# A change to a kernel

A Trainium2 kernel in raw Bass. Each change is traced through the code before it is run; then its result is given, and at the end why.

## The inputs

From the reference program:

~~~python
D_MODEL = 1024
BATCH = 1
SEQ = 256
DEPTH = 1
HEAD_DIM = 64
DIFF_WIDTH = D_MODEL // 2
DIFF_V_DIM = 2 * HEAD_DIM
N_DIFF_HEADS = DIFF_WIDTH // DIFF_V_DIM
MOBA_WIDTH = D_MODEL - DIFF_WIDTH
N_MOBA_HEADS = MOBA_WIDTH // HEAD_DIM
MIX_WIDTH = DIFF_WIDTH + MOBA_WIDTH
DQ_COLS = N_DIFF_HEADS * 2 * HEAD_DIM
DK_COLS = N_DIFF_HEADS * 2 * HEAD_DIM
DV_COLS = N_DIFF_HEADS * DIFF_V_DIM
MQ_COLS = N_MOBA_HEADS * HEAD_DIM
MK_COLS = N_MOBA_HEADS * HEAD_DIM
MV_COLS = N_MOBA_HEADS * HEAD_DIM
IN_WIDTH = DQ_COLS + DK_COLS + DV_COLS + MQ_COLS + MK_COLS + MV_COLS
Q_BLOCK = 128
MOBA_Q_BLOCK = 64
MOBA_BLOCK = 256
MOBA_TOPK = 3
N_BUCKETS = 32
MAX_DISTANCE = 128
N_BIAS_HEADS = N_DIFF_HEADS + N_MOBA_HEADS
N_GROUPS = 4
EXPERTS_PER_GROUP = 8
N_EXPERTS = N_GROUPS * EXPERTS_PER_GROUP
EXPERT_TOPK = 2
EXPERT_FF = D_MODEL // 2
EPS = 1e-6
NEG = -1e30
kernel_name = "hymba_diff_moba_hmoe_block"
_drawn_inputs = setup_inputs
def setup_inputs(seed: int = 0) -> dict:
    key = jax.random.key(seed)
    ks = jax.random.split(key, 24)
    f32 = jnp.float32
    nrm = lambda k, shape, s: jax.random.normal(k, shape, f32) * s
    gain = lambda k, shape: 1.0 + 0.05 * jax.random.normal(k, shape, f32)
    d = D_MODEL
    return {
        "x": nrm(ks[0], (BATCH, SEQ, d), 1.0),
        "c": nrm(ks[1], (BATCH, d), 1.0),
        "w_ada": nrm(ks[2], (DEPTH, d, 6 * d), 0.5 * d ** -0.5),
        "b_ada": nrm(ks[3], (DEPTH, 6 * d), 0.01),
        "pre_mix_gain": gain(ks[4], (DEPTH, d)),
        "post_mix_gain": gain(ks[5], (DEPTH, d)),
        "pre_ffn_gain": gain(ks[6], (DEPTH, d)),
        "post_ffn_gain": gain(ks[7], (DEPTH, d)),
        "w_in": nrm(ks[8], (DEPTH, d, IN_WIDTH), d ** -0.5),
        "lambda_q1": nrm(ks[9], (DEPTH, HEAD_DIM), 0.1),
        "lambda_k1": nrm(ks[10], (DEPTH, HEAD_DIM), 0.1),
        "lambda_q2": nrm(ks[11], (DEPTH, HEAD_DIM), 0.1),
        "lambda_k2": nrm(ks[12], (DEPTH, HEAD_DIM), 0.1),
        "diff_head_gain": gain(ks[13], (DEPTH, DIFF_V_DIM)),
        "w_out": nrm(ks[14], (DEPTH, MIX_WIDTH, d), MIX_WIDTH ** -0.5),
        "rel_bias": nrm(ks[15], (N_BUCKETS, N_BIAS_HEADS), 0.5),
        "w_group": nrm(ks[16], (DEPTH, d, N_GROUPS), d ** -0.5),
        "b_group": nrm(ks[17], (DEPTH, N_GROUPS), 0.01),
        "w_expert": nrm(ks[18], (DEPTH, d, N_EXPERTS), d ** -0.5),
        "b_expert": nrm(ks[19], (DEPTH, N_EXPERTS), 0.01),
        "w_gate": nrm(ks[20], (DEPTH, N_EXPERTS, d, EXPERT_FF), d ** -0.5),
        "w_up": nrm(ks[21], (DEPTH, N_EXPERTS, d, EXPERT_FF), d ** -0.5),
        "w_down": nrm(ks[22], (DEPTH, N_EXPERTS, EXPERT_FF, d), EXPERT_FF ** -0.5),
    }
def setup_inputs(seed=0):
    import zlib
    import numpy as np
    out = dict(_drawn_inputs(seed))
    spreads = {}
    factors = {'post_ffn_gain': 4.15,
     'lambda_q1': 8.0,
     'lambda_k1': 2.767,
     'b_group': 3.262,
     'b_expert': 2.959}
    for name, (base, spread) in spreads.items():
        noise = np.random.default_rng([zlib.crc32(name.encode()), seed]).standard_normal(out[name].shape)
        drawn = base * np.exp(spread * noise) if base else spread * noise
        out[name] = jnp.asarray(drawn.astype(out[name].dtype))
    for name, factor in factors.items():
        out[name] = (out[name] * factor).astype(out[name].dtype)
    return out
~~~

## The kernel

This version passes the check below. Parts that the changes do not touch are left out, as marked.

~~~python
import math
from contextlib import ExitStack
import concourse.bass as bass
from concourse import mybir
P = 128
SEQ, D = 256, 1024
TT = SEQ // P
DC = D // P
HEAD = 64
N_DIFF, N_MOBA = 4, 8
N_BIAS = N_DIFF + N_MOBA
PAIRS = N_DIFF + N_MOBA // 2
N_BUCKETS, MAX_DISTANCE = 32, 128
N_GROUPS, PER_GROUP = 4, 8
N_EXPERTS = N_GROUPS * PER_GROUP
FF = D // 2
FC = FF // P
EPS, NEG = 1e-6, -1e30
# ... lines 19 to 22 left out
UPE = 6
SPLITS = 4
SLOTS = 64
# ... lines 26 to 39 left out
UNIT_AT = {u: n for n, u in enumerate(UNITS)}
ADA_ORDER = [u for u in UNITS if u[0] == "ada"]
# ... lines 42 to 59 left out
def build(nc, x, c, w_ada, b_ada, pre_mix_gain, post_mix_gain, pre_ffn_gain, post_ffn_gain, w_in,
# ... lines 61 to 63 left out
    ALU, ACT, AX = mybir.AluOpType, mybir.ActivationFunctionType, mybir.AxisListType
    ctx = ExitStack()
    with ctx:
        def sb(name, shape, dt=f32, at=ctx):
            return at.enter_context(nc.sbuf_tensor(name, shape, dt))
        def sem(name):
            return ctx.enter_context(nc.semaphore(name))
        W, WL = [], []
        for slot in range(RING):
            with nc.sbuf_tensor(f"W{slot}", [P, UW], f32) as w:
                W.append(w)
            WL.append(sb(f"WL{slot}", [P, UW], f32r))
        X = sb("X", [P, TT, D])
        with nc.sbuf_tensor("Hn", [P, TT, D], f32) as h:
            Hn = h
        HnL = sb("HnL", [P, UW], f32r)
        G2 = sb("G2", [P, D])
        ident = sb("ident", [P, P])
        ones = sb("ones", [P, P])
        ident16 = sb("ident16", [P, P], bf16)
        stack2 = sb("stack2", [P, SLOTS])
        before = sb("before", [P, P])
        slot_no = sb("slot_no", [P, 2 * SLOTS])
        num32 = sb("num32", [P, TT, N_EXPERTS])
        gcols = sb("gcols", [P, DC])
        scol = sb("scol", [P, DC])
        shcol = sb("shcol", [P, DC])
        cS = sb("cS", [P, DC])
        st = sb("st", [P, 64])
        epsb = sb("epsb", [P, 1])
        hgain = sb("hgain", [P, 1])
# ... lines 95 to 114 stand in the diff
        cR, gainR = PT[0:DC, 1, 0:P], PT[0:DC, 1, P:2 * P]
        scaleR, shiftR = PT[0:DC, 1, 2 * P:3 * P], PT[0:DC, 0, 2 * P:3 * P]
# ... lines 117 to 122 stand in the diff
        GU = sb("GU", [P, 2 * FF])
        XT = sb("XT", [P, DC, 2, SLOTS], f32r)
        SG = sb("SG", [P, FC * SLOTS])
        HID = sb("HID", [P, FC, SLOTS])
        HT = sb("HT", [P, FC, 2, SLOTS], f32r)
# ... lines 128 to 134 stand in the diff
        PS = ctx.enter_context(nc.psum_tensor("PS", [P, 8, 512], f32))
        OUT = PS[:, 0:4, :].rearrange("p (t n) f -> p t (n f)", t=TT)
        ACC = PS[:, 4:8, :].rearrange("p (t n) f -> p t (n f)", t=TT)
        line_dram = nc.dram_tensor("line_dram", [N_BIAS, 3 * P], f32).ap()
        unit_in = [sem(f"unit_in{s}") for s in range(RING)]
        spare_in = sem("spare_in")
        ada_used, first_used, win_used = sem("ada_used"), sem("first_used"), sem("win_used")
        first_in = [sem(f"first_in{n}") for n in range(DC)]
        c_mm, gain_mm, gcol_ready, scale_mm, scale_ready, shift_mm, shift_ready, hT_act, hT_dve = (
            sem(n) for n in ("c_mm", "gain_mm", "gcol_ready", "scale_mm", "scale_ready", "shift_mm", "shift_ready", "hT_act", "hT_dve"))
        xT_mm = sem("xT_mm")
        c_in, x_in, ada_b_in, ada_b_rest, pre_gain_in, gain_in, tab_in, lam_in = (
            sem(n) for n in ("c_in", "x_in", "ada_b_in", "ada_b_rest", "pre_gain_in", "gain_in", "tab_in", "lam_in"))
        router_in, hgain_in, line_out, toe_in = (sem(n) for n in ("router_in", "hgain_in", "line_out", "toe_in"))
        mod_zero, rest_zero, consts, table_set, pool_step = (sem(n) for n in ("mod_zero", "rest_zero", "consts", "table_set", "pool_step"))
        c_silu, mod_mm, mod_row = (sem(n) for n in ("c_silu", "mod_mm", "mod_row"))
        stat_sq, stat_std, stat_inv = sem("stat_sq"), sem("stat_std"), sem("stat_inv")
        h_ready, hT_mm, hT_ready = sem("h_ready"), sem("hT_mm"), sem("hT_ready")
        proj_ready, lam_sum, lam_exp, lam_ready = (sem(n) for n in ("proj_ready", "lam_sum", "lam_exp", "lam_ready"))
        score_mm, score_read, negmax, exp_ready, prob_ready = (sem(n) for n in ("score_mm", "score_read", "negmax", "exp_ready", "prob_ready"))
        pt_mm, pt_ready, pv_mm, y_ready = (sem(n) for n in ("pt_mm", "pt_ready", "pv_mm", "y_ready"))
        sq_mm, rms_ready, inv_rms, diag_ready, rms_mm, ydiff_ready = (
# ... lines 157 to 162 stand in the diff
            sem(n) for n in ("onehot_ready", "prep_mm", "gather_mm", "scatT_ready", "xt_ready"))
        gu_read, gt_mm, silu_ready, hid_step, hid_ready = (
            sem(n) for n in ("gu_read", "gt_mm", "silu_ready", "hid_step", "hid_ready"))
        zero_ready, xh_ready, part_ready, rest_ready, h3_ready = (
            sem(n) for n in ("zero_ready", "xh_ready", "part_ready", "rest_ready", "h3_ready"))
        yh_ready, yl_ready, scat_mm = sem("yh_ready"), sem("yl_ready"), sem("scat_mm")
        gu_half, down_half, yh_half, yl_half = sem("gu_half"), sem("down_half"), sem("yh_half"), sem("yl_half")
        cur_ready, pass_shift, final_row, stored = sem("cur_ready"), sem("pass_shift"), sem("final_row"), sem("stored")
        final_scaled = sem("final_scaled")
        gained, warm = sem("gained"), sem("warm")
# ... lines 173 to 194 left out
        def more_passes(eng, most, one_pass, p=1):
# ... lines 196 to 230 left out
        def _(sp):
# ... lines 232 to 260 left out
            def stream(p):
                first = N_EXPERTS * p * UPE
# ... lines 263 to 285 left out
            for part in range(2 * TT):
                t, cols = part // 2, slice(part % 2 * 512, part % 2 * 512 + 512)
# ... lines 288 to 291 left out
        def _(pool):
            def on_all(row, n):
                return bass.AP(row.tensor, row.offset, [[0, P], [1, n]])
# ... lines 295 to 305 left out
            nc.gpsimd.memset(MOD[:, 2 * D:], 0.0).then_inc(rest_zero, 1)
            nc.gpsimd.memset(line[:], NEG).then_inc(pool_step, 1)
            pool.wait_ge(pool_step, 2)
            pool.wait_ge(tab_in, 16)
            spread = buckets()
            for lo, hi, b in spread:
                nc.gpsimd.tensor_scalar(line[:, P - 1 + lo:P + hi], ones[0:N_BIAS, 0:1].to_broadcast([N_BIAS, hi - lo + 1]),
                                        tabT[:, b:b + 1], None, ALU.mult).then_inc(table_set, 1)
            pool.wait_ge(table_set, len(spread))
            pool.dma_start(line_dram, line[:]).then_inc(line_out, 16)
            pool.wait_ge(line_out, 16)
            pool.wait_ge(unit_in[slot_of(UNIT_AT["win", 2, 1])], 16 * uses_of(UNIT_AT["win", 2, 1]))
# ... lines 318 to 325 stand in the diff
                pool.dma_start(brow[:, 0:N_GROUPS], b_group).then_inc(router_in, 16)
                pool.dma_start(brow[:, N_GROUPS:], b_expert).then_inc(router_in, 16)
# ... lines 328 to 333 stand in the diff
                                    st[:, 56:56 + n].rearrange("p (n o) -> p n o", o=1).to_broadcast([P, n, P]),
# ... lines 335 to 368 stand in the diff
                        n = experts_before(i, odd, p)
                        pool.wait_ge(prep_mm, n - 1)
                        prepare(i * 2 + odd, odd, i * 2 + (odd + 1 + at), n)
            all_passes(pool, one_pass)
        @block.scalar
        def _(act):
            def broadcast(row, n):
                return bass.AP(row.tensor, row.offset, [[0, P], [1, n]])
# ... lines 377 to 389 left out
            def root_mean(n, source, squares):
                nc.scalar.activation(squares, source, ACT.Square, accum_out=st[:, n:n + 1]).then_inc(stat_sq, 1)
                act.wait_ge(stat_sq, n + 1)
                nc.scalar.activation(st[:, n:n + 1], st[:, n:n + 1], ACT.Sqrt, bias=epsb[:], scale=1.0 / D).then_inc(stat_std, 1)
# ... lines 394 to 402 left out
            for chunk in (0, 2):
# ... lines 404 to 406 left out
                for k in (2 * chunk, 2 * chunk + 1):
                    nc.scalar.activation(hT[:, k, :], PS[:, 4 + chunk, (k % 2) * SEQ:(k % 2 + 1) * SEQ], ACT.Identity,
                                         bias=shcol[:, k:k + 1], scale=scol[:, k:k + 1]).then_inc(hT_act, 1)
# ... lines 410 to 463 left out
            for g in range(N_DIFF, PAIRS):
# ... lines 465 to 469 left out
                if g == 4:
                    act.wait_ge(sq_mm, 1)
                    nc.scalar.activation(st[:, 56:64], PS[:, 7, 0:N_DIFF * TT], ACT.Sqrt, bias=epsb[:],
                                         scale=1.0 / (2 * HEAD)).then_inc(rms_ready, 1)
                part = g - 2
                act.wait_ge(mod_mm, part - 1)
                into = MOD[:, part * D:(part + 1) * D]
                if part == 4:
                    nc.scalar.activation(into, PS[:, 0:2, :].rearrange("p b f -> p (b f)"), ACT.Identity,
                                         bias=ones[:, 0:1]).then_inc(mod_row, 1)
                else:
                    nc.scalar.copy(into, PS[:, 0:2, :].rearrange("p b f -> p (b f)")).then_inc(mod_row, 1)
                outputs(g)
            nc.scalar.activation(st[:, 14:15], epsb[:], ACT.Sqrt).then_inc(warm, 1)
            act.wait_ge(pv_mm, PAIRS)
            act.wait_ge(gained, 3)
            for u in range(SPLITS):
                act.wait_ge(unit_in[ring_slot(0, u)], 16 * uses_of(BASE + u))
                nc.scalar.copy(WH[:, u, :], W[ring_slot(0, u)][:]).then_inc(hi_ready, 1)
            def h2_transposed(t):
                for g in (2 * t, 2 * t + 1):
# ... lines 491 to 513 stand in the diff
                if p:
                    act.wait_ge(scat_mm, N_EXPERTS * p)
                def split_high(i, odd, u):
                    if ahead(i, odd, u, p):
# ... lines 518 to 522 left out
                    source = Hn[:].rearrange("p t f -> p (t f)") if is_spare(i, odd, u, p) else W[ring_slot(odd, u)][:]
                    nc.scalar.copy(WH[:, (UPE * odd + u) % SPLITS, :], source).then_inc(hi_ready, 1)
# ... lines 525 to 552 left out
                def pair(i):
                    for odd in (0, 1):
                        n = experts_before(i, odd, p)
                        turn = turn_in_pass(i, odd)
# ... lines 557 to 590 left out
        def _(dve):
            steps = [0]
            def link(ins):
                steps[0] += 1
                ins.then_inc(dve_step, 1)
                dve.wait_ge(dve_step, steps[0])
# ... lines 597 to 622 left out
            def inverse(n):
                dve.wait_ge(stat_std, n + 1)
                nc.vector.reciprocal(st[:, 48 + n:49 + n], st[:, n:n + 1]).then_inc(stat_inv, 1)
# ... lines 626 to 656 left out
            def scores(g):
# ... lines 658 to 661 left out
                for t, cols, j in ((0, slice(0, P), slice(P - 1, None, -1)), (1, slice(P, 3 * P), slice(2 * P - 1, None, -1))):
                    if g < N_DIFF:
                        bias = toe[:, g:g + 1, j].to_broadcast([P, 2, cols.stop - cols.start])
                    else:
                        h = N_DIFF + 2 * (g - N_DIFF)
                        bias = toe[:, h:h + 2, j]
# ... lines 668 to 707 left out
            nc.vector.reciprocal(st[:, 56:64], st[:, 56:64]).then_inc(inv_rms, 1)
            def scale_diff(half):
                dve.wait_ge(rms_mm, half + 1)
                yd = qkT[:, 2 * half:2 * half + 2, :].rearrange("p h t -> p (h t)")
                nc.vector.scalar_tensor_tensor(yd, yd, hgain[:], PS[:, 7, :], ALU.mult, ALU.mult).then_inc(ydiff_ready, 1)
# ... lines 713 to 716 left out
            probabilities(7)
            scale_diff(1)
            for u in range(SPLITS):
# ... lines 720 to 777 stand in the diff
            link(nc.vector.tensor_scalar(t1, d, 1.0, None, ALU.add))
# ... lines 779 to 802 stand in the diff
                        return
                    n = units_before(i, odd, p, u)
                    dve.wait_ge(hi_ready, n + 1)
                    source, low = W[ring_slot(odd, u)][:], WL[ring_slot(odd, u)][:]
                    if is_spare(i, odd, u, p):
                        source, low = Hn[:].rearrange("p t f -> p (t f)"), HnL[:]
                    nc.vector.tensor_tensor(low, source,
                                            WH[:, (UPE * odd + u) % SPLITS, :].bitcast(f32), ALU.subtract).then_inc(lo_ready, 1)
                def output_low(buf, done):
                    dve.wait_ge(yh_ready, done)
                    nc.vector.scalar_tensor_tensor(YL[:], PS[:, 2:4, :].rearrange("p b f -> p (b f)"), gcol[:, buf:buf + 1],
                                                   YH[:].bitcast(f32), ALU.mult, ALU.subtract).then_inc(yl_ready, 1)
                def last_output(half, done):
                    cols = slice(half * FF, (half + 1) * FF)
# ... lines 817 to 834 left out
                def pair(i):
                    for odd in (0, 1):
                        n = experts_before(i, odd, p)
                        turn = turn_in_pass(i, odd)
# ... lines 839 to 855 left out
            most = most_tokens(dve)
# ... lines 857 to 871 left out
        def _(pe):
# ... lines 873 to 882 left out
            def column(out, rows, gate):
                pe.wait_ge(gate, 16)
                return nc.tensor.matmul(out, rows, ident[0:DC, 0:DC], start=True, stop=True)
            column(PS[:, 0, 0:DC], cR, c_in).then_inc(c_mm, 1)
            column(PS[:, 1, 0:DC], gainR, pre_gain_in).then_inc(gain_mm, 1)
            def transpose_h(t, before_h, bank):
                pe.wait_ge(h_ready, before_h + t + 1)
                for half in range(2):
                    for k in range(4):
                        last = nc.tensor.transpose(PS[:, bank + 2 * t + half, k * P:(k + 1) * P],
                                                   Hn[:, t, (4 * half + k) * P:(4 * half + k + 1) * P], ident[:])
                    last.then_inc(hT_mm, 1)
            def add_rows(out, part, k):
                return nc.tensor.matmul(out, MOD[:, part * D + k * P:part * D + (k + 1) * P], ones[:, 0:1],
                                        start=False, stop=True, skip_group_check=True)
# ... lines 898 to 1051 left out
            def project_out(t, rows, begin, end):
# ... lines 1053 to 1058 left out
                if end:
                    last.then_inc(out_mm, 1)
            pe.wait_ge(ydiff_ready, 2)
            pe.wait_ge(score_read, 2 * PAIRS)
            project_out(1, [0, 1, 2, 3], True, False)
            weigh_values(7)
            pe.wait_ge(mod_row, 4)
# ... lines 1066 to 1089 stand in the diff
            pe.wait_ge(placed, 1)
# ... lines 1091 to 1097 stand in the diff
                        for t in range(TT):
                            for part in range(3):
                                last = nc.tensor.matmul(PS[:, 2, k * SLOTS:(k + 1) * SLOTS], H3[:, part, t, k * P:(k + 1) * P],
                                                        OH[:, buf, t, 0:SLOTS], start=(t == 0 and part == 0),
                                                        stop=(t == TT - 1 and part == 2))
                    last.then_inc(gather_mm, 1)
                def transpose_gate_up(n, blocks=range(2 * FC)):
                    pe.wait_ge(gu_read, n + 1)
                    for q in blocks:
                        last = nc.tensor.matmul(PS[:, 0, q * SLOTS:(q + 1) * SLOTS], GU[:, q * P:(q + 1) * P], stack2[:],
# ... lines 1108 to 1119 stand in the diff
                        pe.wait_ge(ready, n + 1)
                        for t in range(TT):
                            for half in range(2):
                                last = nc.tensor.matmul(PS[:, 4 + 2 * t + half, :], ST[:, buf, t * P:(t + 1) * P],
# ... lines 1124 to 1126 left out
                def unit(n, at, spare, outs):
                    for high in (True, False):
                        pe.wait_ge(hi_ready if high else lo_ready, n + 1)
                        w = WH[:, at % SPLITS, :] if high else (HnL if spare else WL[ring_slot(0, at)])[:]
# ... lines 1131 to 1140 left out
                def last_down(n):
                    pe.wait_ge(hid_ready, n + 1)
                    for half in range(2):
                        for u in (4, 5):
                            for high in (True, False):
                                pe.wait_ge(hi_ready if high else lo_ready, n * UPE + u + 1)
                                w = WH[:, (UPE + u) % SPLITS, :] if high else WL[ring_slot(0, UPE + u)][:]
                                for kk in range(2):
                                    k = 2 * (u - 4) + kk
                                    at = kk * D + half * FF
# ... lines 1151 to 1155 left out
                def last_scatter(n):
                    for half in range(2):
                        for y, ready, part in ((YH, yh_ready, yh_half), (YL, yl_ready, yl_half)):
                            if half == 0:
                                pe.wait_ge(part, p + 1)
                            else:
                                pe.wait_ge(ready, n + 1)
                            for t in range(TT):
                                last = nc.tensor.matmul(PS[:, 4 + 2 * t + half, :], ST[:, 1, t * P:(t + 1) * P],
                                                        y[:, half * FF:(half + 1) * FF],
                                                        start=False, stop=True, skip_group_check=True)
# ... lines 1167 to 1174 stand in the diff
                            k = 4 * (u % 2) + q
                            return (u // 2, XT[:, k, :, :].rearrange("p a s -> p (a s)"),
                                    k == 0 and high, k == DC - 1 and not high)
# ... lines 1178 to 1186 left out
                def pair(i):
                    for odd in (0, 1):
                        n = experts_before(i, odd, p)
                        turn = turn_in_pass(i, odd)
# ... lines 1191 to 1226 left out
~~~

## The check

Each version is built for the chip and then run in the instruction-level simulator with its race detector on. The run must end, and the outputs must be finite and agree with the reference within bounds. A version can fail by a data race, a semaphore race, a deadlock, NaN or inf, wrong values, a read of memory that it has not written, or a refusal by the build. The simulator fills memory that was never written with NaN and refuses most reads of bytes that still belong to an earlier tile.

## Change 1, to the kernel above

~~~diff
--- before.py
+++ after.py
@@ -95,20 +95,27 @@
         wr = sb("wr", [P, DC, N_GROUPS + N_EXPERTS])
         brow = sb("brow", [1, N_GROUPS + N_EXPERTS])
         LE = N_EXPERTS + 1
-        PG = sb("PG", [P, LE, 2, TT])
+        PG = sb("PG", [P, LE, 4, TT])
         posm = PG[:, :, 0, :].rearrange("p e t -> p t e")
-        gates = PG[:, :, 1, :].rearrange("p e t -> p t e")
-        cur = sb("cur", [P, 2, 2, TT])
+        def gates(part):
+            return PG[:, 0:N_EXPERTS, 1 + part, :].rearrange("p e t -> p t e")
+        cur = sb("cur", [P, 2, TT])
+        cur16 = sb("cur16", [P, 2, 3, TT], bf16)
+        gate16 = sb("gate16", [P, TT, N_EXPERTS], bf16)
         maxcnt = sb("maxcnt", [1, 1], i32)
         rt = sb("rt", [P, 10, TT, N_EXPERTS])
         logits = sb("logits", [P, TT, N_GROUPS + N_EXPERTS])
+        row_part = sb("row_part", [P, N_GROUPS + N_EXPERTS])
+        before16 = sb("before16", [P, P], bf16)
+        ones16 = sb("ones16", [P, P], bf16)
+        m16 = sb("m16", [P, TT, N_EXPERTS], bf16)
         early = ExitStack()
         toe = sb("toe", [P, N_BIAS, SEQ], at=early)
         S = sb("S", [P, 2, 2, 3 * P], at=early)
         PT = sb("PT", [P, 2, 3 * P], at=early)
         tabT = sb("tabT", [N_BIAS, N_BUCKETS], at=early)
         line = sb("line", [N_BIAS, 3 * P], at=early)
-        gain = sb("gain", [P, 3, D], at=early)
+        gain = sb("gain", [P, 2, D], at=early)
         qkT = sb("qkT", [P, 16, SEQ], at=early)
         hT = sb("hT", [P, DC, SEQ], at=early)
         MOD = sb("MOD", [P, 6 * D], at=early)
@@ -117,6 +124,7 @@
         lams = PT[:, 0, 0:4 * HEAD].rearrange("p (n d) -> p n d", n=4)
         early.close()
         sq = MOD[:, 0:D]
+        colR = hT[0:DC, 0, :].rearrange("k (a p) -> k a p", p=P)
         diag = MOD[:, D:2 * D].rearrange("p (n q) -> p n q", n=N_DIFF * TT)
         WH = sb("WH", [P, SPLITS, UW], f32r)
         H3 = sb("H3", [P, 3, TT, D], bf16)
@@ -128,7 +136,6 @@
         YH = sb("YH", [P, D], f32r)
         YL = sb("YL", [P, D], f32r)
         OH = sb("OH", [P, 2, TT, 2 * SLOTS], bf16)
-        OG = sb("OG", [P, 2, TT, 2 * SLOTS])
         ST = sb("ST", [P, 2, SEQ], f32r)
         gcol = sb("gcol", [P, 2])
         junk = W[0][:, 0:D]
@@ -157,6 +164,10 @@
             sem(n) for n in ("sq_mm", "rms_ready", "inv_rms", "diag_ready", "rms_mm", "ydiff_ready"))
         out_mm, x2_ready, logit_mm, dve_step = (sem(n) for n in ("out_mm", "x2_ready", "logit_mm", "dve_step"))
         group_sub, group_exp, pair_sub, pair_exp = (sem(n) for n in ("group_sub", "group_exp", "pair_sub", "pair_exp"))
+        y_sq, y_scaled, stat_sum, col_in, col_mm, red_ready, row_mm, row_ready = (
+            sem(n) for n in ("y_sq", "y_scaled", "stat_sum", "col_in", "col_mm", "red_ready", "row_mm", "row_ready"))
+        cast_ready, h2_ready, first_onehot, gates_ready, pg_filled = (
+            sem(n) for n in ("cast_ready", "h2_ready", "first_onehot", "gates_ready", "pg_filled"))
         routed, pos_mm, placed = (sem(n) for n in ("routed", "pos_mm", "placed"))
         hi_ready, lo_ready, split_used = sem("hi_ready"), sem("lo_ready"), sem("split_used")
         onehot_ready, prep_mm, gather_mm, scatT_ready, xt_ready = (
@@ -318,8 +329,8 @@
             pool.dma_start(toe[:], bass.AP(line_dram.tensor, 0, [[1, P], [3 * P, N_BIAS], [1, SEQ]])).then_inc(toe_in, 16)
             pool.wait_ge(unit_in[slot_of(UNIT_AT["win", 3, 1])], 16 * uses_of(UNIT_AT["win", 3, 1]))
             with nc.allow_non_contiguous_dma(reason="router columns"):
-                pool.dma_start(gain[:, 1, :], on_all(post_mix_gain, D)).then_inc(gain_in, 16)
-                pool.dma_start(gain[:, 2, :], on_all(pre_ffn_gain, D)).then_inc(gain_in, 16)
+                pool.dma_start(gain[:, 0, :], on_all(post_mix_gain, D)).then_inc(gain_in, 16)
+                pool.dma_start(gain[:, 1, :], on_all(pre_ffn_gain, D)).then_inc(gain_in, 16)
                 pool.dma_start(G2[:], on_all(post_ffn_gain, D)).then_inc(gain_in, 16)
                 pool.dma_start(wr[:, :, 0:N_GROUPS], w_group[0].rearrange("(k p) n -> p k n", p=P)).then_inc(router_in, 16)
                 pool.dma_start(wr[:, :, N_GROUPS:], w_expert[0].rearrange("(k p) n -> p k n", p=P)).then_inc(router_in, 16)
@@ -328,6 +339,11 @@
             pool.wait_ge(consts, 2)
             nc.gpsimd.tensor_copy(ident16[:], ident[:]).then_inc(consts, 1)
             nc.gpsimd.tensor_tensor(stack2[:], ident[:, 0:SLOTS], ident[:, SLOTS:P], ALU.add).then_inc(consts, 1)
+            nc.gpsimd.tensor_copy(before16[:], before[:]).then_inc(consts, 1)
+            nc.gpsimd.tensor_copy(ones16[:], ones[:]).then_inc(consts, 1)
+            nc.gpsimd.memset(PG[:], -1.0).then_inc(pool_step, 1)
+            pool.wait_ge(pool_step, 3)
+            nc.gpsimd.memset(PG[:, :, 1:4, :], 0.0).then_inc(pg_filled, 1)
             pool.wait_ge(inv_rms, 1)
             n = N_DIFF * TT
             nc.gpsimd.tensor_tensor(diag, ident[:].rearrange("p (o q) -> p o q", o=1).to_broadcast([P, n, P]),
@@ -335,34 +351,45 @@
                                     ALU.mult).then_inc(diag_ready, 1)
             pool.wait_ge(gain_in, 48)
             pool.wait_ge(mod_row, 1)
-            nc.gpsimd.tensor_tensor(MOD[:, 2 * D:3 * D], MOD[:, 2 * D:3 * D], gain[:, 1, :], ALU.mult).then_inc(gained, 1)
+            nc.gpsimd.tensor_tensor(MOD[:, 2 * D:3 * D], MOD[:, 2 * D:3 * D], gain[:, 0, :], ALU.mult).then_inc(gained, 1)
             pool.wait_ge(mod_row, 3)
-            nc.gpsimd.tensor_tensor(MOD[:, 4 * D:5 * D], MOD[:, 4 * D:5 * D], gain[:, 2, :], ALU.mult).then_inc(gained, 1)
+            nc.gpsimd.tensor_tensor(MOD[:, 4 * D:5 * D], MOD[:, 4 * D:5 * D], gain[:, 1, :], ALU.mult).then_inc(gained, 1)
+            pool.wait_ge(gained, 2)
+            for part in range(2):
+                pool.dma_start(colR[:, part, :], MOD[0:1, (3 + part) * D:(4 + part) * D].rearrange("o (k p) -> o k p", p=P)).then_inc(col_in, 16)
             pool.wait_ge(mod_row, 4)
             nc.gpsimd.tensor_tensor(G2[:], G2[:], MOD[:, 5 * D:], ALU.mult).then_inc(gained, 1)
             def column(e, buf):
-                nc.gpsimd.tensor_copy(cur[:, buf, :, :], PG[:, bass.ds(e, 1), :, :].rearrange("p e a t -> p (e a) t")).then_inc(cur_ready, 1)
+                nc.gpsimd.tensor_copy(cur[:, buf, :], PG[:, bass.ds(e, 1), 0, :].rearrange("p e t -> p (e t)")).then_inc(cur_ready, 1)
             def prepare(e, buf, m, n):
                 pool.wait_ge(cur_ready, m)
                 if not isinstance(n, int) or n:
-                    pool.wait_ge(onehot_ready, n * (2 * TT))
+                    pool.wait_ge(onehot_ready, n * (TT + 1))
                 column(e + 1, 1 - buf)
                 for t in range(TT):
-                    nc.gpsimd.tensor_scalar(OH[:, buf, t, :], slot_no[:], cur[:, buf, 0, t:t + 1], None,
+                    nc.gpsimd.tensor_scalar(OH[:, buf, t, :], slot_no[:], cur[:, buf, t:t + 1], None,
                                             ALU.is_equal).then_inc(onehot_ready, 1)
-                for t in range(TT):
-                    nc.gpsimd.tensor_scalar(OG[:, buf, t, :], slot_no[:], cur[:, buf, 0, t:t + 1],
-                                            cur[:, buf, 1, t:t + 1], ALU.is_equal, ALU.mult).then_inc(onehot_ready, 1)
+                nc.gpsimd.tensor_copy(cur16[:, buf, :, :], PG[:, bass.ds(e, 1), 1:4, :].rearrange("p e a t -> p (e a) t")).then_inc(onehot_ready, 1)
             def one_pass(p):
                 at = (N_EXPERTS + 1) * p
                 if p == 0:
+                    pool.wait_ge(cast_ready, 1)
+                    nc.gpsimd.tensor_tensor(Hn[:, 0, :], Hn[:, 0, :], H3[:, 0, 0, :], ALU.subtract).then_inc(rest_ready, 1)
+                    pool.wait_ge(cast_ready, 2)
+                    pool.wait_ge(rest_ready, 1)
+                    nc.gpsimd.tensor_tensor(H3[:, 2, 0, :], Hn[:, 0, :], H3[:, 1, 0, :], ALU.subtract).then_inc(h3_ready, 1)
+                    pool.wait_ge(part_ready, 1)
+                    nc.gpsimd.tensor_tensor(Hn[:, 1, :], Hn[:, 1, :], H3[:, 0, 1, :], ALU.subtract).then_inc(rest_ready, 1)
                     pool.wait_ge(placed, 1)
+                    nc.gpsimd.tensor_copy(cur[:, 1, :], PG[:, 1, 0, :]).then_inc(cur_ready, 2)
+                    pool.wait_ge(gates_ready, 1)
+                    nc.gpsimd.tensor_copy(cur16[:, 0, :, :], PG[:, 0, 1:4, :]).then_inc(onehot_ready, TT + 1)
                 else:
                     pool.wait_ge(pass_shift, p)
                     pool.wait_ge(prep_mm, N_EXPERTS * p)
                     pool.wait_ge(cur_ready, at)
-                column(0, 0)
-                prepare(0, 0, at + 1, N_EXPERTS * p)
+                    column(0, 0)
+                    prepare(0, 0, at + 1, N_EXPERTS * p)
                 prepare(1, 1, at + 2, N_EXPERTS * p + 1)
                 with pool.Fori(1, N_EXPERTS // 2) as i:
                     for odd in (0, 1):
@@ -491,23 +518,28 @@
                     act.wait_ge(hT_mm, g + 1)
                     nc.scalar.copy(hT[:, 4 * (g % 2):4 * (g % 2) + 4, t * P:(t + 1) * P],
                                    PS[:, 4 + g, :].rearrange("p (k t) -> p k t", k=4)).then_inc(hT_ready, 1)
+            def root(n):
+                nc.scalar.activation(st[:, n:n + 1], st[:, n:n + 1], ACT.Sqrt, bias=epsb[:], scale=1.0 / D).then_inc(stat_std, 1)
             for t in range(TT):
                 act.wait_ge(out_mm, t + 1)
-                root_mean(2 + 2 * t, OUT[:, t, :], sq)
+                nc.scalar.activation(sq[:, 0:FF], OUT[:, t, 0:FF], ACT.Square, accum_out=st[:, 16 + 2 * t:17 + 2 * t]).then_inc(y_sq, 1)
+                act.wait_ge(y_scaled, t + 1)
+                nc.scalar.activation(sq[:, FF:D], OUT[:, t, FF:D], ACT.Square, accum_out=st[:, 17 + 2 * t:18 + 2 * t]).then_inc(stat_sq, 1)
+                act.wait_ge(stat_sum, t + 1)
+                root(2 + 2 * t)
                 if t:
                     h2_transposed(0)
-                act.wait_ge(x2_ready, t + 1)
+                    h2_transposed(1)
+                act.wait_ge(x2_ready, 2 * t + 2)
                 root_mean(3 + 2 * t, X[:, t, :], sq)
-            h2_transposed(1)
-            for part in range(2):
-                for t in range(TT):
-                    if part:
-                        act.wait_ge(rest_ready, t + 1)
-                    nc.scalar.copy(H3[:, part, t, :], Hn[:, t, :]).then_inc(part_ready, 1)
-            act.wait_ge(group_sub, 1)
+            act.wait_ge(h2_ready, TT)
+            nc.scalar.copy(H3[:, 0, 1, :], Hn[:, 1, :]).then_inc(part_ready, 1)
+            act.wait_ge(group_sub, TT)
             nc.scalar.activation(rt[:, 0, :, 0:N_GROUPS], rt[:, 0, :, 0:N_GROUPS], ACT.Exp).then_inc(group_exp, 1)
-            act.wait_ge(pair_sub, 1)
+            act.wait_ge(pair_sub, TT)
             nc.scalar.activation(st[:, 44:46], st[:, 44:46], ACT.Exp).then_inc(pair_exp, 1)
+            act.wait_ge(rest_ready, TT)
+            nc.scalar.copy(H3[:, 1, 1, :], Hn[:, 1, :]).then_inc(part_ready, 1)
             nc.scalar.activation(st[:, 15:16], epsb[:], ACT.Silu).then_inc(warm, 1)
             act.wait_ge(pos_mm, 1)
             def one_pass(p):
@@ -720,58 +752,109 @@
                 dve.wait_ge(hi_ready, u + 1)
                 nc.vector.tensor_tensor(WL[ring_slot(0, u)][:], W[ring_slot(0, u)][:], WH[:, u, :].bitcast(f32),
                                         ALU.subtract).then_inc(lo_ready, 1)
-            dve.wait_ge(gained, 3)
-            for t in range(TT):
+            dve.wait_ge(col_mm, 1)
+            dve.wait_ge(router_in, 64)
+            both = wr[:].rearrange("p k n -> p (k n)")
+            weighed = rt[:].rearrange("p a t n -> p (a t n)")[:, 0:DC * (N_GROUPS + N_EXPERTS)]
+            link(nc.vector.tensor_copy(shcol[:], PS[:, 7, 0:DC]))
+            link(nc.vector.tensor_copy(scol[:], PS[:, 7, DC:2 * DC]))
+            def on_rows(col):
+                return col.rearrange("p (k o) -> p k o", o=1).to_broadcast([P, DC, N_GROUPS + N_EXPERTS])
+            link(nc.vector.tensor_tensor(weighed.rearrange("p (k n) -> p k n", k=DC), wr[:], on_rows(shcol[:]), ALU.mult))
+            nc.vector.tensor_reduce(row_part[:], weighed.rearrange("p (k n) -> p n k", k=DC), AX.X, ALU.add).then_inc(red_ready, 1)
+            nc.vector.tensor_tensor(wr[:], wr[:], on_rows(scol[:]), ALU.mult).then_inc(red_ready, 1)
+            num4 = num32[:, 0, 0:N_GROUPS]
+            num = num32[:, 0, :]
+            def scale_rows(t):
+                dve.wait_ge(out_mm, t + 1)
+                nc.vector.tensor_tensor(Hn[:, t, FF:D], OUT[:, t, FF:D], MOD[:, 2 * D + FF:3 * D], ALU.mult).then_inc(y_scaled, 1)
+                dve.wait_ge(y_sq, t + 1)
+                link(nc.vector.tensor_tensor(Hn[:, t, 0:FF], OUT[:, t, 0:FF], MOD[:, 2 * D:2 * D + FF], ALU.mult))
+                dve.wait_ge(stat_sq, 3 + 2 * t)
+                nc.vector.tensor_tensor(st[:, 2 + 2 * t:3 + 2 * t], st[:, 16 + 2 * t:17 + 2 * t], st[:, 17 + 2 * t:18 + 2 * t],
+                                        ALU.add).then_inc(stat_sum, 1)
+            def add_rows(t):
                 n = 2 + 2 * t
-                dve.wait_ge(stat_sq, n + 1)
-                link(nc.vector.tensor_tensor(Hn[:, t, :], OUT[:, t, :], MOD[:, 2 * D:3 * D], ALU.mult))
                 inverse(n)
                 dve.wait_ge(stat_inv, n + 1)
-                nc.vector.scalar_tensor_tensor(X[:, t, :], Hn[:, t, :], st[:, 48 + n:49 + n], X[:, t, :],
-                                               ALU.mult, ALU.add).then_inc(x2_ready, 1)
-                dve.wait_ge(x2_ready, t + 1)
+                dve.wait_ge(y_scaled, t + 1)
+                for half in range(2):
+                    cols = slice(half * FF, (half + 1) * FF)
+                    nc.vector.scalar_tensor_tensor(X[:, t, cols], Hn[:, t, cols], st[:, 48 + n:49 + n], X[:, t, cols],
+                                                   ALU.mult, ALU.add).then_inc(x2_ready, 1)
+            def modulate_rows(t):
+                dve.wait_ge(x2_ready, 2 * t + 2)
                 link(nc.vector.tensor_tensor(Hn[:, t, :], X[:, t, :], MOD[:, 4 * D:5 * D], ALU.mult))
-                inverse(n + 1)
-                dve.wait_ge(stat_inv, n + 2)
-                nc.vector.scalar_tensor_tensor(Hn[:, t, :], Hn[:, t, :], st[:, 49 + n:50 + n], MOD[:, 3 * D:4 * D],
-                                               ALU.mult, ALU.add).then_inc(h_ready, 1)
+            def shift_rows(t):
+                n = 3 + 2 * t
+                inverse(n)
+                dve.wait_ge(stat_inv, n + 1)
+                nc.vector.scalar_tensor_tensor(Hn[:, t, :], Hn[:, t, :], st[:, 48 + n:49 + n], MOD[:, 3 * D:4 * D],
+                                               ALU.mult, ALU.add).then_inc(h2_ready, 1)
+            def route(t):
+                def one(k):
+                    return st[:, k + t:k + t + 1]
+                gm, m1, m2, first, d = one(32), one(36), one(38), one(46), one(44)
+                R = [rt[:, k, t, :] for k in range(10)]
+                G, E = logits[:, t, 0:N_GROUPS], logits[:, t, N_GROUPS:]
+                def first_of(vals, most, scratch, numbers):
+                    link(nc.vector.scalar_tensor_tensor(scratch, vals, most, numbers, ALU.is_equal, ALU.mult))
+                    link(nc.vector.tensor_reduce(first, scratch, AX.X, ALU.min))
+                dve.wait_ge(logit_mm, t + 1)
+                link(nc.vector.scalar_tensor_tensor(logits[:, t, :], PS[:, t, 0:N_GROUPS + N_EXPERTS], st[:, 51 + 2 * t:52 + 2 * t], row_part[:],
+                                                    ALU.mult, ALU.add))
+                link(nc.vector.tensor_reduce(gm, G, AX.X, ALU.max))
+                nc.vector.tensor_scalar(R[0][:, 0:N_GROUPS], G, gm, None, ALU.subtract).then_inc(group_sub, 1)
+                first_of(G, gm, R[1][:, 0:N_GROUPS], num4)
+                link(nc.vector.tensor_scalar(R[3][:, 0:N_GROUPS], num4, first, NEG, ALU.not_equal, ALU.mult))
+                link(nc.vector.tensor_tensor(R[4].rearrange("p (g j) -> p g j", g=N_GROUPS), E.rearrange("p (g j) -> p g j", g=N_GROUPS),
+                                             R[3][:, 0:N_GROUPS].rearrange("p (g o) -> p g o", o=1).to_broadcast([P, N_GROUPS, PER_GROUP]),
+                                             ALU.add))
+                link(nc.vector.tensor_reduce(m1, R[4], AX.X, ALU.max))
+                first_of(R[4], m1, R[5], num)
+                link(nc.vector.tensor_scalar(R[6], num, first, None, ALU.is_equal))
+                link(nc.vector.scalar_tensor_tensor(R[7], R[6], 3.0 * NEG, R[4], ALU.mult, ALU.add))
+                link(nc.vector.tensor_reduce(m2, R[7], AX.X, ALU.max))
+                nc.vector.tensor_tensor(d, m2, m1, ALU.subtract).then_inc(pair_sub, 1)
+                first_of(R[7], m2, R[8], num)
+                link(nc.vector.tensor_scalar(R[9], num, first, None, ALU.is_equal))
+                nc.vector.tensor_tensor(m16[:, t, :], R[6], R[9], ALU.add).then_inc(routed, 1)
+            dve.wait_ge(gained, 3)
+            scale_rows(0)
+            add_rows(0)
+            modulate_rows(0)
+            shift_rows(0)
+            scale_rows(1)
+            dve.wait_ge(row_mm, 1)
+            nc.vector.tensor_copy(row_part[:], PS[:, 1, 0:N_GROUPS + N_EXPERTS]).then_inc(row_ready, 1)
+            dve.wait_ge(h2_ready, 1)
+            nc.vector.tensor_copy(H3[:, 0, 0, :], Hn[:, 0, :]).then_inc(cast_ready, 1)
+            add_rows(1)
+            modulate_rows(1)
+            dve.wait_ge(rest_ready, 1)
+            nc.vector.tensor_copy(H3[:, 1, 0, :], Hn[:, 0, :]).then_inc(cast_ready, 1)
+            dve.wait_ge(row_ready, 1)
+            route(0)
+            shift_rows(1)
+            route(1)
             nc.vector.memset(GU[:, 0:256], 0.0).then_inc(zero_ready, 1)
-            for t in range(TT):
-                dve.wait_ge(hT_mm, 2 * (t + 1))
-                dve.wait_ge(part_ready, t + 1)
-                nc.vector.tensor_tensor(Hn[:, t, :], Hn[:, t, :], H3[:, 0, t, :], ALU.subtract).then_inc(rest_ready, 1)
             R = [rt[:, k, :, :] for k in range(10)]
-            L = logits[:]
-            G, E = L[:, :, 0:N_GROUPS], L[:, :, N_GROUPS:]
             g4 = lambda k: rt[:, k, :, 0:N_GROUPS]
+            gw, d, t1 = (st[:, a:a + 2] for a in (34, 44, 40))
             def spread(v, n):
                 return v.rearrange("p (t o) -> p t o", o=1).to_broadcast([P, TT, n])
-            def first_of(vals, most, k, n):
-                a, b = rt[:, k, :, 0:n], rt[:, k + 1, :, 0:n]
-                link(nc.vector.tensor_tensor(a, vals, spread(most, n), ALU.is_equal))
-                link(nc.vector.tensor_tensor(b, a, num32[:, :, 0:n], ALU.mult))
-                link(nc.vector.tensor_reduce(st[:, 46:48], b, AX.X, ALU.min))
-                link(nc.vector.tensor_tensor(a, num32[:, :, 0:n], spread(st[:, 46:48], n), ALU.is_equal))
-                return a
-            dve.wait_ge(logit_mm, 1)
-            link(nc.vector.tensor_copy(L, PS[:, 0, 0:TT * 36].rearrange("p (t n) -> p t n", t=TT)))
-            gm, gw, m1, m2, d, t1 = (st[:, a:a + 2] for a in (32, 34, 36, 38, 44, 40))
-            link(nc.vector.tensor_reduce(gm, G, AX.X, ALU.max))
-            nc.vector.tensor_tensor(g4(0), G, spread(gm, N_GROUPS), ALU.subtract).then_inc(group_sub, 1)
-            gsel = first_of(G, gm, 1, N_GROUPS)
-            link(nc.vector.tensor_scalar(g4(3), gsel, -1.0, -NEG, ALU.add, ALU.mult))
-            link(nc.vector.tensor_tensor(R[4].rearrange("p t (g j) -> p t g j", g=N_GROUPS),
-                                         E.rearrange("p t (g j) -> p t g j", g=N_GROUPS),
-                                         g4(3).rearrange("p t (g o) -> p t g o", o=1).to_broadcast([P, TT, N_GROUPS, PER_GROUP]),
-                                         ALU.add))
-            link(nc.vector.tensor_reduce(m1, R[4], AX.X, ALU.max))
-            o1 = first_of(R[4], m1, 5, N_EXPERTS)
-            link(nc.vector.scalar_tensor_tensor(R[7], o1, 3.0 * NEG, R[4], ALU.mult, ALU.add))
-            link(nc.vector.tensor_reduce(m2, R[7], AX.X, ALU.max))
-            nc.vector.tensor_tensor(d, m2, m1, ALU.subtract).then_inc(pair_sub, 1)
-            o2 = first_of(R[7], m2, 8, N_EXPERTS)
+            dve.wait_ge(pg_filled, 1)
+            dve.wait_ge(pos_mm, 1)
+            dve.wait_ge(routed, TT)
+            place = PS[:, 1, 0:TT * N_EXPERTS].rearrange("p (t n) -> p t n", t=TT)
+            link(nc.vector.scalar_tensor_tensor(R[1], place, 1.0, m16[:], ALU.add, ALU.mult))
+            link(nc.vector.tensor_scalar(posm[:, :, 0:N_EXPERTS], R[1], -1.0, None, ALU.add))
+            for t in range(TT):
+                nc.vector.tensor_scalar(OH[:, 0, t, :], slot_no[:], PG[:, 0, 0, t:t + 1], None, ALU.is_equal).then_inc(first_onehot, 1)
+            nc.vector.tensor_reduce(maxcnt[:], PS[0:1, 1, 64:64 + N_EXPERTS], AX.X, ALU.max).then_inc(placed, 1)
+            dve.wait_ge(part_ready, 2)
+            nc.vector.tensor_tensor(H3[:, 2, 1, :], Hn[:, 1, :], H3[:, 1, 1, :], ALU.subtract).then_inc(h3_ready, 1)
             dve.wait_ge(group_exp, 1)
-            nc.vector.tensor_tensor(R[2], o1, o2, ALU.add).then_inc(routed, 1)
             link(nc.vector.tensor_reduce(gw, g4(0), AX.X, ALU.add))
             link(nc.vector.reciprocal(gw, gw))
             dve.wait_ge(pair_exp, 1)
@@ -779,24 +862,20 @@
             link(nc.vector.reciprocal(t1, t1))
             link(nc.vector.tensor_tensor(t1, t1, gw, ALU.mult))
             link(nc.vector.tensor_tensor(d, d, t1, ALU.mult))
-            link(nc.vector.tensor_tensor(R[6], o1, spread(t1, N_EXPERTS), ALU.mult))
-            link(nc.vector.tensor_tensor(R[9], o2, spread(d, N_EXPERTS), ALU.mult))
-            link(nc.vector.memset(PG[:], -1.0))
-            link(nc.vector.memset(PG[:, :, 1, :], 0.0))
-            link(nc.vector.tensor_tensor(gates[:, :, 0:N_EXPERTS], R[6], R[9], ALU.add))
-            dve.wait_ge(routed, 1)
-            dve.wait_ge(pos_mm, 1)
-            place = PS[:, 1, 0:TT * N_EXPERTS].rearrange("p (t n) -> p t n", t=TT)
-            link(nc.vector.scalar_tensor_tensor(R[1], place, 1.0, R[2], ALU.add, ALU.mult))
-            link(nc.vector.tensor_scalar(posm[:, :, 0:N_EXPERTS], R[1], -1.0, None, ALU.add))
-            nc.vector.tensor_reduce(maxcnt[:], PS[0:1, 1, 64:64 + N_EXPERTS], AX.X, ALU.max).then_inc(placed, 1)
-            for t in range(TT):
-                dve.wait_ge(part_ready, TT + t + 1)
-                nc.vector.tensor_tensor(H3[:, 2, t, :], Hn[:, t, :], H3[:, 1, t, :], ALU.subtract).then_inc(h3_ready, 1)
+            link(nc.vector.tensor_tensor(R[5], R[6], spread(t1, N_EXPERTS), ALU.mult))
+            link(nc.vector.tensor_tensor(R[8], R[9], spread(d, N_EXPERTS), ALU.mult))
+            link(nc.vector.tensor_tensor(R[3], R[5], R[8], ALU.add))
+            for part in range(3):
+                if part < 2:
+                    link(nc.vector.tensor_copy(gate16[:], R[3]))
+                    link(nc.vector.tensor_copy(gates(part), gate16[:]))
+                    link(nc.vector.tensor_tensor(R[3], R[3], gates(part), ALU.subtract))
+                else:
+                    nc.vector.tensor_copy(gates(part), R[3]).then_inc(gates_ready, 1)
             def one_pass(p):
                 if p:
                     dve.wait_ge(scat_mm, N_EXPERTS * p)
-                    dve.wait_ge(onehot_ready, 2 * TT * N_EXPERTS * p)
+                    dve.wait_ge(onehot_ready, (TT + 1) * N_EXPERTS * p)
                     nc.vector.tensor_scalar(PG[:, :, 0, :], PG[:, :, 0, :], -float(SLOTS), None, ALU.add).then_inc(pass_shift, 1)
                 def split_low(i, odd, u):
                     if ahead(i, odd, u, p):
@@ -1066,24 +1145,40 @@
             project_out(0, [0, 1, 2, 3], True, False)
             pe.wait_ge(y_ready, N_DIFF + PAIRS)
             project_out(0, [4, 5, 6, 7], False, True)
+            pe.wait_ge(col_in, 32)
+            for part in range(2):
+                last = nc.tensor.matmul(PS[:, 7, part * DC:(part + 1) * DC], colR[:, part, :], ident[0:DC, 0:DC], start=True, stop=True)
+            last.then_inc(col_mm, 1)
             project_out(1, [4, 5, 6, 7], False, True)
-            pe.wait_ge(router_in, 64)
+            pe.wait_ge(red_ready, 1)
+            pe.wait_ge(x2_ready, 1)
+            nc.tensor.matmul(PS[:, 1, 0:N_GROUPS + N_EXPERTS], ones[:], row_part[:], start=True, stop=False)
+            nc.tensor.matmul(PS[:, 1, 0:N_GROUPS + N_EXPERTS], ones[0:1, :], brow[0:1, :], start=False, stop=True).then_inc(row_mm, 1)
             for t in range(TT):
-                transpose_h(t, 2, 4)
+                for half in range(2):
+                    pe.wait_ge(x2_ready, 2 * t + half + 1)
+                    for k in range(4):
+                        last = nc.tensor.transpose(PS[:, 4 + 2 * t + half, k * P:(k + 1) * P],
+                                                   X[:, t, (4 * half + k) * P:(4 * half + k + 1) * P], ident[:])
+                    last.then_inc(hT_mm, 1)
+            pe.wait_ge(red_ready, 2)
+            for t in range(TT):
                 pe.wait_ge(hT_ready, 2 * (t + 1))
-                lg = PS[:, 0, t * 36:(t + 1) * 36]
+                if t:
+                    pe.wait_ge(row_ready, 1)
                 for k in range(DC):
-                    nc.tensor.matmul(lg, hT[:, k, t * P:(t + 1) * P], wr[:, k, :], start=(k == 0), stop=False)
-                last = nc.tensor.matmul(lg, ones[0:1, :], brow[0:1, :], start=False, stop=True)
-            last.then_inc(logit_mm, 1)
-            pe.wait_ge(routed, 1)
-            m0, m1 = rt[:, 2, 0, :], rt[:, 2, 1, :]
+                    last = nc.tensor.matmul(PS[:, t, 0:N_GROUPS + N_EXPERTS], hT[:, k, t * P:(t + 1) * P], wr[:, k, :],
+                                            start=(k == 0), stop=(k == DC - 1))
+                last.then_inc(logit_mm, 1)
+            pe.wait_ge(consts, 9)
+            pe.wait_ge(routed, TT)
+            m0, m1 = m16[:, 0, :], m16[:, 1, :]
             E = N_EXPERTS
-            nc.tensor.matmul(PS[:, 1, 0:E], before[:], m0, start=True, stop=True)
-            nc.tensor.matmul(PS[:, 1, E:2 * E], ones[:], m0, start=True, stop=False)
-            nc.tensor.matmul(PS[:, 1, E:2 * E], before[:], m1, start=False, stop=True)
-            nc.tensor.matmul(PS[:, 1, 2 * E:3 * E], ones[:], m0, start=True, stop=False)
-            nc.tensor.matmul(PS[:, 1, 2 * E:3 * E], ones[:], m1, start=False, stop=True).then_inc(pos_mm, 1)
+            nc.tensor.matmul(PS[:, 1, 0:E], before16[:], m0, start=True, stop=True)
+            nc.tensor.matmul(PS[:, 1, E:2 * E], ones16[:], m0, start=True, stop=False)
+            nc.tensor.matmul(PS[:, 1, E:2 * E], before16[:], m1, start=False, stop=True)
+            nc.tensor.matmul(PS[:, 1, 2 * E:3 * E], ones16[:], m0, start=True, stop=False)
+            nc.tensor.matmul(PS[:, 1, 2 * E:3 * E], ones16[:], m1, start=False, stop=True).then_inc(pos_mm, 1)
             pe.wait_ge(zero_ready, 1)
             for b in range(4):
                 nc.tensor.matmul(PS[:, 4 + b, :], ident16[:], GU[:, 0:256].bitcast(bf16), start=True, stop=True)
@@ -1091,7 +1186,10 @@
             pe.wait_ge(h3_ready, TT)
             def one_pass(p):
                 def gather(n, buf, turn):
-                    pe.wait_ge(onehot_ready, n * (2 * TT) + TT)
+                    if turn or p:
+                        pe.wait_ge(onehot_ready, n * (TT + 1) + TT)
+                    else:
+                        pe.wait_ge(first_onehot, TT)
                     if turn == 2 or p:
                         pe.wait_ge(yl_ready, n - 1)
                     for k in range(DC):
@@ -1108,12 +1206,13 @@
                                                 start=True, stop=True)
                     last.then_inc(gt_mm, 1)
                 def prepare(n, buf):
-                    pe.wait_ge(onehot_ready, (n + 1) * (2 * TT))
+                    pe.wait_ge(onehot_ready, (n + 1) * (TT + 1))
                     for t in range(TT):
                         nc.tensor.transpose(PS[:, 1, :].bitcast(bf16)[:, t * P:(t + 1) * P], OH[:, buf, t, :], ident16[:])
                     for t in range(TT):
-                        last = nc.tensor.matmul(PS[:, 1, SEQ:SEQ + 1], OG[:, buf, t, :], ones[:, 0:1],
-                                                start=(t == 0), stop=(t == TT - 1))
+                        for part in range(3):
+                            last = nc.tensor.matmul(PS[:, 1, SEQ:SEQ + 1], OH[:, buf, t, :], cur16[:, buf, part, t:t + 1],
+                                                    start=(t == 0 and part == 0), stop=(t == TT - 1 and part == 2))
                     last.then_inc(prep_mm, 1)
                 def scatter(n, buf):
                     for y, ready in ((YH, yh_ready), (YL, yl_ready)):
@@ -1167,8 +1266,9 @@
                     last.then_inc(scat_mm, 1)
                 def gate_up(n, i, odd):
                     pe.wait_ge(xt_ready, n + 1)
-                    pe.wait_ge(scatT_ready, n * 2 + 2)
                     for u in range(4):
+                        if u == 2:
+                            pe.wait_ge(scatT_ready, n * 2 + 2)
                         if u == 3 and is_last(i, odd):
                             transpose_last_gate()
                         def into(q, high):
~~~

### Trace

1. The hunks in order.
- Tiles: `PG` grows to four planes, `cur` and `gates` change, small tiles are added; `gain` shrinks from `[P, 3, D]` to `[P, 2, D]` in the `early` stack.
- `colR` views `hT`; `OG` goes; semaphores are added.
- Pool: gains re-indexed, casts, `PG` fills, `colR` DMAs, a new `prepare`, splits of H3.
- ACT: half-row squares, `root`, changed H3 casts.
- DVE: folded router weights, `scale_rows` to `route`, placement before gates, three bf16 gate parts.
- PE: column matmuls into bank 7, row term into bank 1, transposes of X, logits in banks 0 and 1, bf16 counts, new gather and prepare waits.

2. Could the `early` resize move aliases? `early.close()` frees the stack, and `WH` is allocated next, so `WH` starts where `toe` started. Bytes from that base: toe 12·256·4 = 12288; S 4·384·4 = 6144, to 18432; PT 3072, to 21504; tabT 128, to 21632; line 1536, to 23168. Old gain ended at 23168 + 12288 = 35456; new gain ends at 31360. So `qkT` now covers 31360 to 47744, at 1024 bytes per index. All sizes are multiples of 32.

3. How long is `WH`? `HnL` is `[P, UW]` and takes the difference of Hn viewed as 2·1024 elements, so UW is 2048. WH is 4·2048·4 = 32768 bytes, 0 to 32768, and slot 3 covers 24576 to 32768. Formerly its end fell in `gain[:, 2]`, and qkT began 2688 bytes above it. Now slot 3 covers qkT bytes 31360 to 32768: all of `qkT[:, 0, :]` and 384 bytes of `qkT[:, 1, :]`.

4. Are those qkT bytes live when slot 3 is written? `scale_diff` writes `qkT[:, 2 * half:2 * half + 2, :]`, so indices 0 to 3 hold the differential outputs. `project_out(0, [0, 1, 2, 3], True, False)` consumes rows 0 to 3 after `ydiff_ready` 2. Its operand line is left out, but these outputs are what rows 0 to 3 name.

5. ACT writes with `nc.scalar.copy(WH[:, u, :], W[ring_slot(0, u)][:])`, after `pv_mm` ≥ PAIRS = 8, `gained` ≥ 3 and `unit_in`. On PE the order is project_out(1, rows 0-3), weigh_values(7), wait `mod_row` 4, project_out(0, rows 0-3). The eighth `pv_mm` fits weigh_values(7), ahead of project_out(0). `gained` 3 comes from Pool's G2 product, which needs `mod_row` 4, and ACT itself raises that. Neither wait follows project_out(0). The WH writes for u = 0, 1, 2 touch only dead toe, S, PT, tabT, line and gain; u = 3 reaches qkT.

6. Could `unit_in` for u = 3 close it? It would only if the load into that ring slot waited for project_out(0). The ring map and the SP waits are left out. Output-weight units are naturally late in `UNITS`, and a ring of many slots would make an earlier unit the predecessor; no printed line supplies the order. The DVE's `dve.wait_ge(hi_ready, u + 1)` follows the write. So the PE read and ACT write stand unordered on the printed lines. The Trainium skill's architecture page says engines synchronize only through semaphores. Finding: a data race on qkT[:, 0:2].

7. Do later tiles overlap badly too? H3 is 32768 to 45056, over qkT; its first writes follow `scale_rows(1)`, which waits `out_mm` 2. GU's memset is 45056 to 46080, later still. OH begins at 65536 inside MOD part 2 (64128 to 68224), whose last read is in `scale_rows(1)`; OH is written after routing. These close.

8. `colR` in hT: the DMA waits `gained` 2, hence `mod_row` 3. Projection reads of hT are left out; the later ACT overwrite follows `hT_mm`, which PE raises after the column matmuls. Bank 7 is read by linked DVE copies before `x2_ready`, and PE writes bank 7 only after x2_ready 4.

9. Do the ACT and DVE halves collide in PSUM? For t = 0, ACT reads bank 0 and DVE bank 1; ACT takes bank 1 after `y_scaled` 1, DVE bank 0 after `y_sq` 1. For t = 1 the same holds for banks 2 and 3 with values 2. The row matmul into bank 1 waits `x2_ready` 1, which is behind `stat_sum`, hence behind ACT's read and the linked DVE one. Disjoint.

10. Counts: stat_sq is 2 before; half squares and root_mean give 3, 4, 5, 6, matching `3 + 2 * t` and n + 1. stat_std gives 3, 4, 5, 6 and `inverse` waits n + 1. x2_ready runs 1 to 4; ACT waits 2 and 4. No deadlock shows: PE's row needs x2_ready 1, and DVE waits `row_mm` only after add_rows(0).

11. Logits: `wr` is scaled in place after the reduce reads `weighed`; PE waits `red_ready` 2. The row term uses `row_part`, copied from bank 1 before t = 1 logits (`row_ready`). The rms factor is st 51 and 53, written by `inverse`; for t = 1, shift_rows(1) precedes route(1). `(num4 != first)*NEG` masks other groups. The algebra agrees.

12. One-hot: at p = 0 Pool adds 2 to `cur_ready` and TT + 1 = 3 to `onehot_ready`; prepare(1) waits 2 and 3. PE gather waits `first_onehot` 2 for expert 0, then 3 + 2 = 5 for expert 1. The middle expert n waits 3n + 2, the last 95. Three bf16 gate parts sum to about fp32. `consts` 9 depends on left-out increments.

13. Weighing: counts, banks and operands close; the one open place is WH slot 3 against qkT rows 0 and 1 after the gain tile shrank by 4096 bytes. The race is expected to be reported first; stale or overwritten values would be the numerical effect behind it. The forecast is a data race, with the doubt lying in the unseen ring loads and project_out operand.

Verdict before the run: it fails with a data race (chance of passing: 24 in 100).

### Result

The version failed with a data race.

~~~text
RaceCondition: Single-core race (core 0)
WRITE(WH) without proper synchronization with prior op READ(qkT) which is PE instruction #335, but this WRITE is only synchronized with PE instructions through #333.
Prior Instruction I-3890 :  PE Matmult out=[dt.float32@PS_set+512:[[4096, 128], [1, 512]]] in=[dt.float32@W0_set+512:[[2048, 128], [1, 512]], dt.float32@qkT_set:[[4096, 128], [1, 128]]] start_tensor_calc=True stop_tensor_calc=False tile_size=(128, 128) tile_position=(0, 0) 
Current Instruction I-1191 : ACT TensorCopy wait:S[unit_in7]>=64 out=[dt.float32r@WH_set+6144:[[8192, 128], [1, 2048]]] in=[dt.float32@W7_set:[[2048, 128], [1, 2048]]]  update:S[hi_ready]++1
~~~

## Trying a fix

Steps 3 to 5 found this fault: ACT's write at `WH_set+6144` is slot 3, and PE #335, reading `qkT_set`, is `project_out(0, [0, 1, 2, 3], True, False)`, while ACT is synchronized only through #333. Slot 3 alone needs a wait behind that call; `out_mm` 1 supplies it.

~~~diff
--- before.py
+++ after.py
@@ -513,4 +513,6 @@
             for u in range(SPLITS):
                 act.wait_ge(unit_in[ring_slot(0, u)], 16 * uses_of(BASE + u))
+                if u == SPLITS - 1:
+                    act.wait_ge(out_mm, 1)
                 nc.scalar.copy(WH[:, u, :], W[ring_slot(0, u)][:]).then_inc(hi_ready, 1)
             def h2_transposed(t):
~~~

The first `out_mm` comes from the last matmul of `project_out(0, [4, 5, 6, 7], False, True)`, after every read of `qkT` rows 0 and 1, and the layout stays as it is. The second increment follows the first on PE, so the count is safe. PE should need nothing from the fourth `hi_ready` before it. The risks are a hidden second fault: the left-out `consts` increments, or the interleaved `PG` planes that Pool reads while DVE writes gates. Chance of passing: 77 in 100.

The patched version passed the check.

The pass confirms that waiting for `out_mm` 1 before the fourth copy closes the race and makes no deadlock; the patched version was not run on a chip. The patch cures the fault and keeps the smaller `gain`. It orders a little more than the race needs: slot 3 now also waits for rows 4 to 7 of the first row tile. Naming the reported matmul, and calling its reads the last of `qkT` rows 0 and 1, guessed at left-out lines.

## Why change 1 failed

The rule is from the Trainium skill's architecture page: engines run in parallel and synchronize only through semaphores. Accesses of two engines to the same bytes, at least one of them a write, therefore need an order; ACT and PE accesses to disjoint SBUF addresses, as here, do not.

Disjoint addresses protected these lines before the change. `qkT` began at 35456, above the 32768 bytes of `WH`, so ACT's copies could run ahead of the projection without harm. A chip could overwrite projection operands before PE reads them; not run.

The trace in hindsight. Steps 2 to 5 decided it: the 31360 start, slot 3's range and the missing wait. Step 9 slips in one word: the DVE read of bank 1 is not the `link` one, which reads bank 0, but the one that raises `y_scaled`; `add_rows` waits for `y_scaled`, so the order it concludes holds. Step 5 placed the eighth `pv_mm` at `weigh_values(7)` by guess, and steps 4 and 6 rested on the left-out `project_out` operand and SP ring waits. The message settles the last two: the matmul reads `qkT`, and `unit_in7` supplies no order past #333. It does not name the instruction that raises the eighth `pv_mm`. The patched version keeps the change's other waits, the bank use and `consts` 9, so step 12's open count held in the simulator.

To carry over. When a tile in a closed allocation stack changes size, re-add the offsets of every tile after it and compare them with the tiles that reuse the space: an order may have rested on addresses alone, with no semaphore behind it.
